# A change to a kernel

A Trainium2 kernel in raw Bass. Each change is traced through the code before it is run; then its result is given, and at the end why.

## The inputs

From the reference program:

~~~python
D_MODEL = 1024
BATCH = 1
SEQ = 512
DEPTH = 2
N_HEADS = 4
HEAD_DIM = D_MODEL // N_HEADS
BLOCK = 128
D_FF = 2816
N_EXPERTS = 8
TOP_K = 2
D_FF_EXPERT = D_FF // 4
PLE_DIM = 256
N_A = DEPTH // 2
N_B = DEPTH - N_A
N_DENSE = (DEPTH + 1) // 2
N_MOE = DEPTH // 2
DEEPNORM_ALPHA = (2.0 * DEPTH) ** 0.25
DEEPNORM_BETA = (8.0 * DEPTH) ** -0.25
FORGET_BIAS_INIT = 2.0
LN_EPS = 1e-5
kernel_name = "yoco_stickbreak_fox_moe_deepnorm"
_drawn_inputs = setup_inputs
def setup_inputs(seed: int = 0) -> dict:
    key = jax.random.key(seed)
    ks = jax.random.split(key, 20)
    d = D_MODEL
    f32 = jnp.float32
    sd = d ** -0.5
    beta = DEEPNORM_BETA
    nrm = lambda k, shape: jax.random.normal(k, shape, f32)
    x = nrm(ks[0], (BATCH, SEQ, d))
    p = nrm(ks[1], (DEPTH, BATCH, SEQ, PLE_DIM))
    qkv_col_scale = jnp.concatenate([jnp.ones((2 * d,), f32), jnp.full((d,), beta, f32)])
    a_w_qkv = nrm(ks[2], (N_A, d, 3 * d)) * sd * qkv_col_scale
    a_w_o = nrm(ks[3], (N_A, d, d)) * sd * beta
    kvf_col_scale = jnp.concatenate([jnp.ones((d,), f32), jnp.full((d,), beta, f32),
                                     jnp.ones((N_HEADS,), f32)])
    kvf_w = nrm(ks[4], (d, 2 * d + N_HEADS)) * sd * kvf_col_scale
    kvf_b_f = FORGET_BIAS_INIT + 0.1 * nrm(ks[5], (N_HEADS,))
    b_w_q = nrm(ks[6], (N_B, d, d)) * sd
    b_w_o = nrm(ks[7], (N_B, d, d)) * sd * beta
    ffn_w_gu = nrm(ks[8], (N_DENSE, d, 2 * D_FF)) * sd
    ffn_w_down = nrm(ks[9], (N_DENSE, D_FF, d)) * (D_FF ** -0.5) * beta
    moe_w_router = nrm(ks[10], (N_MOE, d, N_EXPERTS)) * sd
    moe_w_gu = nrm(ks[11], (N_MOE, N_EXPERTS, d, 2 * D_FF_EXPERT)) * sd
    moe_w_down = nrm(ks[12], (N_MOE, N_EXPERTS, D_FF_EXPERT, d)) * (D_FF_EXPERT ** -0.5) * beta
    ple_w_proj = nrm(ks[13], (DEPTH, PLE_DIM, d)) * (PLE_DIM ** -0.5) * beta
    ple_w_gate = nrm(ks[14], (DEPTH, d, d)) * sd
    ln_g = 1.0 + 0.02 * nrm(ks[15], (DEPTH, 2, d))
    ln_b = 0.02 * nrm(ks[16], (DEPTH, 2, d))
    return {"x": x, "p": p, "a_w_qkv": a_w_qkv, "a_w_o": a_w_o,
            "kvf_w": kvf_w, "kvf_b_f": kvf_b_f, "b_w_q": b_w_q, "b_w_o": b_w_o,
            "ffn_w_gu": ffn_w_gu, "ffn_w_down": ffn_w_down,
            "moe_w_router": moe_w_router, "moe_w_gu": moe_w_gu, "moe_w_down": moe_w_down,
            "ple_w_proj": ple_w_proj, "ple_w_gate": ple_w_gate,
            "ln_g": ln_g, "ln_b": ln_b}
def setup_inputs(seed=0):
    import zlib
    import numpy as np
    out = dict(_drawn_inputs(seed))
    spreads = {}
    factors = {'kvf_b_f': 64.0}
    for name, (base, spread) in spreads.items():
        noise = np.random.default_rng([zlib.crc32(name.encode()), seed]).standard_normal(out[name].shape)
        drawn = base * np.exp(spread * noise) if base else spread * noise
        out[name] = jnp.asarray(drawn.astype(out[name].dtype))
    for name, factor in factors.items():
        out[name] = (out[name] * factor).astype(out[name].dtype)
    return out
~~~

## The kernel

This version passes the check below. Parts that the changes do not touch are left out, as marked.

~~~python
from contextlib import ExitStack
import concourse.bass as bass
from concourse import mybir
F32 = mybir.dt.float32
R32 = mybir.dt.float32r
U32 = mybir.dt.uint32
I32 = mybir.dt.int32
ACT = mybir.ActivationFunctionType
ALU = mybir.AluOpType
AX = mybir.AxisListType
P = 128
SEQ = 512
D = 1024
KD = D // P
TT = SEQ // P
# ... lines 16 to 19 left out
KF = FF // P
NE = 8
FE = 704
FC = (3 * P, FE - 3 * P)
KE = -(-FE // P)
FE_LAST = FE - (KE - 1) * P
# ... lines 26 to 33 left out
RAW = 4
SPLIT = 2
DEEP = 4
CH = 1536
# ... lines 38 to 40 left out
PHASES = [
# ... lines 42 to 44 left out
    ("proj1", 4, KP * 256), ("moe", NE * 12, 4 * FC[0]), ("gate1", 8, KD * P),
# ... lines 46 to 70 left out
SLOTS = 6
# ... lines 72 to 77 left out
def out_bank(half, t, n):
    return half * (2 if n <= 2 else 4) + t
# ... lines 80 to 115 left out
def build(nc, x, p, a_w_qkv, a_w_o, kvf_w, kvf_b_f, b_w_q, b_w_o, ffn_w_gu, ffn_w_down,
          moe_w_router, moe_w_gu, moe_w_down, ple_w_proj, ple_w_gate, ln_g, ln_b, out):
    with ExitStack() as ctx:
# ... lines 119 to 129 left out
        def sem(name):
            return ctx.enter_context(nc.semaphore(name))
# ... lines 132 to 136 left out
        w_hi = [sb(f"w_hi{i}", [P, CH], R32) for i in range(SPLIT)]
        w_lo = [sb(f"w_lo{i}", [P, CH], R32) for i in range(SPLIT)]
        ring = raw + [at(f"ring{i}", [P, CH], F32, base + 6 * i * 1024) for i in range(SLOTS - RAW)]
# ... lines 140 to 188 left out
        G = (place[0] + 63) // 64 * 64
        KB = 1024
# ... lines 191 to 207 left out
        he = at("he", [P, TT, KE * P], F32, G + 16 * KB)
        het_hi = at("het_hi", [P, KE, SEQ], R32, G + 28 * KB)
        het_lo = at("het_lo", [P, KE, SEQ], R32, G + 40 * KB)
# ... lines 211 to 228 left out
        w_hi += [at(f"w_hi{i}", [P, CH], R32, G + (68 + 12 * (i - SPLIT)) * KB) for i in range(SPLIT, DEEP)]
        w_lo += [at(f"w_lo{i}", [P, CH], R32, G + (74 + 12 * (i - SPLIT)) * KB) for i in range(SPLIT, DEEP)]
# ... lines 231 to 242 left out
        gate_hi = w_hi + [at(f"gate_hi{i}", [P, 2 * 512], R32, lo_mem + 4 * i * KB) for i in range(RAW)]
        gate_lo = w_lo + [at(f"gate_lo{i}", [P, 2 * 512], R32, raw_mem + 6 * i * KB) for i in range(RAW)]
# ... lines 245 to 259 left out
        bank = [ctx.enter_context(nc.psum_tensor(f"bank{i}", [P, 512], F32)) for i in range(8)]
# ... lines 261 to 269 left out
        hi_ready = sem("hi_ready")
        lo_ready = sem("lo_ready")
# ... lines 272 to 302 left out
        masks = sem("masks")
        sp_ready = sem("sp_ready")
        sp_hi_ready = sem("sp_hi_ready")
        sp_lo_ready = sem("sp_lo_ready")
        tail_done = sem("tail_done")
        a_ready = sem("a_ready")
        a_hi_ready = sem("a_hi_ready")
        a_lo_ready = sem("a_lo_ready")
        mixed = sem("mixed")
        mix_hi = sem("mix_hi")
        mix_lo = sem("mix_lo")
        f_done = sem("f_done")
        f_split = sem("f_split")
        f_turned = sem("f_turned")
        f_step = sem("f_step")
        f_act = sem("f_act")
        c_done = sem("c_done")
        sides_ready = sem("sides_ready")
        side_step = sem("side_step")
        v_hi_ready = sem("v_hi_ready")
        v_ready = sem("v_ready")
        z2_done = sem("z2_done")
        max_ready = sem("max_ready")
        e_ready = sem("e_ready")
        inv_ready = sem("inv_ready")
        w_ready = sem("w_ready")
        w_turned = sem("w_turned")
        wt_hi_ready = sem("wt_hi_ready")
        wt_ready = sem("wt_ready")
        router_done = sem("router_done")
        logits_turned = sem("logits_turned")
        route_step = sem("route_step")
        gate_exp = sem("gate_exp")
        gate_step = sem("gate_step")
        slot_step = sem("slot_step")
        ranked = sem("ranked")
        slots_ready = sem("slots_ready")
        tiles_ready = sem("tiles_ready")
        rows_turned = sem("rows_turned")
        rows_copied = sem("rows_copied")
        projected = sem("projected")
        split_step = sem("split_step")
        one_hot = sem("one_hot")
        list_done = sem("list_done")
# ... lines 347 to 352 stand in the diff
        xg_hi_ready = sem("xg_hi_ready")
        xg_ready = sem("xg_ready")
        silu_ready = sem("silu_ready")
        he_ready = sem("he_ready")
        he_turned = sem("he_turned")
        het_hi_ready = sem("het_hi_ready")
        het_ready = sem("het_ready")
        banks_out = sem("banks_out")
        rows_stored = sem("rows_stored")
        y_stored = sem("y_stored")
        y_free = sem("y_free")
        y_loaded = [sem(f"y_loaded{t}") for t in range(4)]
        x_returned = [sem(f"x_returned{t}") for t in range(4)]
        y_first_loaded = [sem(f"y_first_loaded{t}") for t in range(4)]
        rows_loaded = sem("rows_loaded")
        x_scaled = sem("x_scaled")
        first_added = sem("first_added")
        second_added = sem("second_added")
        centre_ready = sem("centre_ready")
        gained = sem("gained")
        spread_ready = sem("spread_ready")
        root_ready = sem("root_ready")
        scale_ready = sem("scale_ready")
        x3_ready = sem("x3_ready")
        x3_turned = sem("x3_turned")
        x3_hi = sem("x3_hi")
        x3_lo = sem("x3_lo")
        gate_done = sem("gate_done")
        sig_ready = sem("sig_ready")
        gate_scaled = sem("gate_scaled")
        out_ready = sem("out_ready")
        def cols(w, c, n=P):
            return w.rearrange("(k p) n -> p k n", p=P)[:, :, bass.ds(c, n)]
        def view(slot, k):
            return raw[slot][:, :].rearrange("p (k n) -> p k n", k=k)
        def flat(slot, k, n):
            return ring[slot][:, 0:k * n].rearrange("p (k n) -> p k n", k=k)
        BUILT = 8
        CONSTS = 2
        block = ctx.enter_context(nc.Block())
        @block.sync
        def _(sp_eng):
            def slot_free(q, j):
                sp_eng.wait_ge(lo_ready, 4 * q + j - RAW + 1)
# ... lines 397 to 404 left out
            for part in range(4):
                f = slice(part * 256, (part + 1) * 256)
# ... lines 407 to 458 left out
            def raw_free(e, c):
                if c < RAW:
                    sp_eng.wait_ge(lo_ready, L0 - RAW + c + 1)
                elif c < SLOTS:
                    sp_eng.wait_ge(rows_copied, TT)
                e, c = (e, c - SLOTS) if c >= SLOTS else (e - 1, c + 12 - SLOTS)
                sp_eng.wait_ge(lo_ready, low_count(e, c))
            with experts(nc, sp_eng) as e:
                for c in range(8):
                    half, up, kh = c // 4, c // 2 % 2, c % 2
                    col = up * FE + half * FC[0]
                    if c == 3:
                        sp_eng.wait_ge(xg_loaded, 16 * TT)
                    src = moe_w_gu[0][bass.ds(e, 1), kh * 4 * P:(kh + 1) * 4 * P, col:col + FC[half]]
                    raw_free(e, c)
                    sp_eng.dma_start(flat(c % SLOTS, 4, FC[half]), src.rearrange("e (k p) n -> p (e k) n", p=P)
                                     ).then_inc(raw_loaded[c % SLOTS], 16)
                for c in range(4):
# ... lines 477 to 482 left out
                    if c >= 2:
                        src = moe_w_down[0][bass.ds(e, 1), (KE - 1) * P:FE, col:col + 512]
                        sp_eng.dma_start(ring[s][0:FE_LAST, 1024:1536], src.rearrange("e p n -> (e p) n")
                                         ).then_inc(last_loaded[c - 2], 16)
            def load_gate(c):
                if c < SLOTS:
                    raw_free(NE, c)
                else:
                    sp_eng.wait_ge(lo_ready, low_count(NE, c - RAW))
# ... lines 492 to 512 left out
            for t in range(TT):
                for h in range(2):
                    f = slice(h * 512, (h + 1) * 512)
# ... lines 516 to 587 left out
        def _(pe):
            def mm3(o, s_hi, s_lo, m_hi, m_lo, start, stop):
                pe.matmul(o, s_hi, m_hi, start=start, stop=False, skip_group_check=True)
                pe.matmul(o, s_hi, m_lo, start=False, stop=False, skip_group_check=True)
                return pe.matmul(o, s_lo, m_hi, start=False, stop=stop, skip_group_check=True)
            def weights(q, j):
                pe.wait_ge(lo_ready, 4 * q + j + 1)
            def gate_weights(c):
                pe.wait_ge(lo_ready, low_count(NE, c))
            def expert_weights(e, c):
                pe.wait_ge(lo_ready, low_count(e, c))
# ... lines 599 to 601 left out
            def tiles(name, m_hi, m_lo, ahead=0, slots=SPLIT, arriving=None, between={}, mixed_before=None):
                def step(q, i, j, last):
                    if arriving is not None and isinstance(i, int) and i == 0 and j < 2:
# ... lines 605 to 609 left out
                        for k in range(KD + LAG):
# ... lines 611 to 614 left out
                            for c, kk in ((0, k), (1, k - LAG)):
                                if 0 <= kk < KD:
                                    w = slice(kk * P, (kk + 1) * P)
                                    mm = mm3(bank[c][:, :], w_hi[c][:, w], w_lo[c][:, w], m_hi[:, kk, :], m_lo[:, kk, :],
                                             kk == 0, kk == KD - 1)
                                    if kk == KD - 1:
# ... lines 621 to 632 left out
                    for k in range(KD):
                        if mixed_before is not None and isinstance(i, int) and i == j == 0:
                            pe.wait_ge(mix_lo, mixed_before + k + 1)
                        w = slice(k * P, (k + 1) * P)
                        mm = mm3(bank[j][:, :], w_hi[j % slots][:, w], w_lo[j % slots][:, w], m_hi[:, k, :], m_lo[:, k, :],
# ... lines 638 to 642 left out
            def value_chunk(l, c):
# ... lines 644 to 646 left out
                for t in range(TT):
                    for k in range(4):
                        w, kk = slice(k * 256, (k + 1) * 256), c % 2 * 4 + k
                        mm = mm3(bank[4 + t // 2][:, t % 2 * 256:(t % 2 + 1) * 256], x_hi[:, kk, t * P:(t + 1) * P],
                                 x_lo[:, kk, t * P:(t + 1) * P], w_hi[c % 2][:, w], w_lo[c % 2][:, w],
                                 kk == 0 and t % 2 == 0, kk == KD - 1)
# ... lines 653 to 673 left out
            def embed_tile(name, j):
# ... lines 675 to 684 left out
                for k in range(KP):
                    w = slice(c + k * P, c + (k + 1) * P)
                    mm = mm3(bank[EMBED_BANK[name] + j][:, :], w_hi[s][:, w], w_lo[s][:, w],
                             pt_hi[0][:, k, :], pt_lo[0][:, k, :], k == 0, k == KP - 1)
                mm.then_inc(chunk_done, 1)
            def embed_rows(j):
                if j == 0:
                    pe.wait_ge(turned_lo, KD + 2 * KP)
                else:
                    pe.wait_ge(rows_copied, j + 1)
                weights(BASE["proj1"] // RAW, j)
                for t in range(TT):
                    for k in range(KP):
                        w, s = slice(k * 256, (k + 1) * 256), slice(t * P, (t + 1) * P)
                        mm = mm3(bank[PROJ_BANKS[j] + t // 2][:, t % 2 * 256:(t % 2 + 1) * 256], pt_hi[1][:, k, s],
                                 pt_lo[1][:, k, s], w_hi[j % 2][:, w], w_lo[j % 2][:, w], k == 0, k == KP - 1)
# ... lines 701 to 718 left out
            def scores_a(h):
                for g, n in enumerate(reversed(range(TT))):
# ... lines 721 to 725 left out
                    for d in range(DT):
                        f = DT * h + d
                        mm3(bank[g][:, 0:WID[n]], k_hi[:, f, n * P:(n + 1) * P], k_lo[:, f, n * P:(n + 1) * P],
# ... lines 729 to 747 left out
            def mix_a(h):
# ... lines 749 to 751 left out
                for d in range(DT):
                    c = slice(h * DH + d * P, h * DH + (d + 1) * P)
                    for n in range(TT):
                        if d == 0 and n % 2 == 0:
                            pe.wait_ge(v_ready, 2 * h + n // 2 + 1)
                        mm = mm3(bank[6 + d][:, n * P:], v_hi[:, n, c], v_lo[:, n, c], sp_part(h, n, 0), sp_part(h, n, 1),
# ... lines 758 to 774 left out
            def down_step(q, i, j, last):
# ... lines 776 to 778 left out
                for k in range(KF // 2):
                    w, kk = slice(k * P, (k + 1) * P), j % 2 * (KF // 2) + k
                    mm = mm3(bank[j // 2][:, :], w_hi[j % 2][:, w], w_lo[j % 2][:, w], h_hi[:, kk, :], h_lo[:, kk, :],
                             kk == 0, kk == KF - 1)
# ... lines 783 to 794 left out
            for k in range(KD):
                mm = mm3(bank[4][0:H, :], w_f_hi[:, k, :], w_f_lo[:, k, :], x_hi[:, k, :], x_lo[:, k, :], k == 0, k == KD - 1)
# ... lines 797 to 810 left out
            def scores_b(h):
                pe.wait_ge(sides_ready, h + 1)
                for m in range(TT):
# ... lines 814 to 817 left out
                    for d in range(DT):
                        f = DT * h + d
                        mm3(bank[m][:, 0:WB[m]], q_hi[:, f, m * P:(m + 1) * P], q_lo[:, f, m * P:(m + 1) * P],
# ... lines 821 to 832 left out
            def mix_b(h):
                pe.wait_ge(wt_ready, TT * (h + 1))
                pe.wait_ge(mix_lo, KD + DT * h)
                for d in range(DT):
                    c = slice(h * DH + d * P, h * DH + (d + 1) * P)
                    for n in range(TT):
                        if d == 0 and n % 2 == 0:
                            pe.wait_ge(v_ready, 2 * (H + h) + n // 2 + 1)
                        mm = mm3(bank[6 + d][:, n * P:], v_hi[:, n, c], v_lo[:, n, c], wt[:, n, DT * h, n * P:],
# ... lines 842 to 859 left out
            def turn_rows(t):
                if t == 0:
                    pe.wait_ge(projected, 1)
                if t == 3:
                    pe.wait_ge(rows_copied, 1)
# ... lines 865 to 877 left out
                mm = pe.matmul(bank[7][:, (m + 1) * NE:(TT + 1) * NE].rearrange("p (t e) -> p t e", e=NE), ones[:, :],
                               sel_any[:, m:m + 1, :].to_broadcast([P, TT - m, NE]), start=False, stop=m == TT - 1,
                               skip_group_check=True)
            mm.then_inc(ranked, 1)
            turn_rows(2)
            turn_rows(3)
            embed_rows(1)
            pe.wait_ge(slots_ready, 1)
            for s in range(2 * TT):
                c, t = s // TT, s % TT
                pe.wait_ge(one_hot, s + 1)
                mm = pe.matmul(bank[6][:, 0:SLOT_TILES], lane_hot[:, c, t, :], tile_hot[:, c, t, :],
                               start=s == 0, stop=s == 2 * TT - 1)
            mm.then_inc(list_done, 1)
            embed_rows(2)
            embed_rows(3)
            pe.wait_ge(tiles_ready, 1)
            def count(e):
                return pe.value_load(tiles_i[0:1, bass.ds(e, 1)], min_val=1, max_val=TT)
            def turn_tile(t):
                for k in range(KD):
                    mm = pe.transpose(bank[6 - t % 2 * 2 + k // 4][:, k % 4 * P:(k % 4 + 1) * P],
                                      xg[:, t, k * P:(k + 1) * P], ident[:, :])
                return mm
            def turn_first(e):
                pe.wait_ge(xg_loaded, 16 * TT * e + 16 * TT)
                turn_tile(0).then_inc(first_turned, 1)
            def turn_x(e, count_e):
                def body(n):
                    pe.wait_ge(first_turned, e + 1)
                    pe.nop().then_inc(xg_turned, share(0, n))
                    for t in range(1, n):
                        if t >= 2:
                            pe.wait_ge(xg_ready, TT * e + t - 1)
                        turn_tile(t).then_inc(xg_turned, share(t, n))
                by_tiles(pe, count_e, body)
            q0 = BASE["moe"] // RAW
            def first_half(t, c, e):
                half, up, kh = c // 4, c // 2 % 2, c % 2
                for k in range(4):
                    w, kk = slice(k * FC[half], (k + 1) * FC[half]), kh * 4 + k
                    mm = mm3(bank[4 * up + t][:, 0:FC[half]], x_hi[:, kk, t * P:(t + 1) * P],
                             x_lo[:, kk, t * P:(t + 1) * P], w_hi[c % DEEP][:, w], w_lo[c % DEEP][:, w],
                             kk == 0, kk == KD - 1)
                return mm
# ... lines 923 to 931 stand in the diff
                for t in range(n):
                    pe.wait_ge(he_ready, 8 * e + half * TT + t + 1)
                    for k in range(3):
                        mm = pe.transpose(bank[hidden_bank(half, t, n)][:, k * P:(k + 1) * P],
                                          he[:, t, (3 * half + k) * P:(3 * half + k + 1) * P], ident[:, :])
                    mm.then_inc(he_turned, share(t, n))
            def expert(e):
                here, after = count(e), count(e + 1)
                def body(n):
                    for c in range(8):
                        expert_weights(e, c)
                        if c == 0:
                            pe.wait_ge(xg_ready, TT * e + TT)
                            pe.wait_ge(banks_out, 8 * e + (4 if n <= 2 else 8))
                        if c == 2:
                            pe.wait_ge(banks_out, 8 * e + 8)
                        if c == 4:
                            pe.wait_ge(silu_ready, 8 * e + TT)
                        if c == 6 and n > 2:
                            pe.wait_ge(het_ready, 8 * e + TT)
                        for t in range(n):
                            mm = first_half(t, c, e)
                        mm.then_inc(chunk_done, 1)
                        if c == (5 if n <= 2 else 4):
                            turn_hidden(e, 0, n)
                    expert_weights(e, 8)
                    if n <= 2:
                        pe.wait_ge(het_ready, 8 * e + TT)
                    pe.wait_ge(silu_ready, 8 * e + 2 * TT)
                    for t in range(n):
                        mm = second_half(t, 0, n)
                    mm.then_inc(chunk_done, 1)
                    turn_hidden(e, 1, n)
                    if n <= 2:
                        expert_weights(e, 9)
                        for t in range(n):
                            mm = second_half(t, 1, n)
                        mm.then_inc(chunk_done, 1)
                    if n > 2:
                        pe.wait_ge(het_ready, 8 * e + 2 * TT)
                    turn_first(e + 1)
                    pe.wait_ge(het_ready, 8 * e + 2 * TT)
                    turn_x(e + 1, after)
                    for c in range(2 if n <= 2 else 1, 4):
                        expert_weights(e, 8 + c)
# ... lines 977 to 1012 left out
            for t in range(TT):
                for h in range(2):
                    if t >= 2:
                        pe.wait_ge(sig_ready, 2 * (t - 2) + h + 1)
                    for c in range(4):
# ... lines 1018 to 1023 left out
                        for kk in range(2):
                            w, k = slice(kk * 512, (kk + 1) * 512), 2 * c + kk
                            mm = mm3(bank[t % 2 * 2 + h][:, :], turned3_hi[t % 2][:, k, :], turned3_lo[t % 2][:, k, :],
# ... lines 1027 to 1029 left out
        def _(act):
            def split_hi(q, j, n, last64=None):
# ... lines 1032 to 1034 left out
                if last64 is None:
                    act.copy(w_hi[j % 2][:, 0:n], raw[j][:, 0:n]).then_inc(hi_ready, 1)
                else:
                    act.wait_ge(last_loaded[j // 2], last64)
                    act.copy(w_hi[j % 2][:, 0:1024], raw[j][:, 0:1024])
                    act.copy(w_hi[j % 2][0:FE_LAST, 1024:1536], raw[j][0:FE_LAST, 1024:1536]).then_inc(hi_ready, 1)
# ... lines 1041 to 1046 left out
            def deep_ahead(q, i, j):
                if 4 * i + j + DEEP - 1 < COUNT["gate1"]:
# ... lines 1049 to 1051 left out
                    act.copy(w_hi[c % DEEP][:, 0:SIZE["gate1"]], raw[c % RAW][:, 0:SIZE["gate1"]]).then_inc(hi_ready, 1)
# ... lines 1053 to 1063 left out
            def value_hi(l, g):
                for b in range(2):
# ... lines 1066 to 1069 left out
                    act.copy(v_hi[:, 2 * b:2 * b + 2, g * 256:(g + 1) * 256],
                             bank[4 + b][:, :].rearrange("p (t n) -> p t n", t=2)).then_inc(v_hi_ready, 1)
            def embed_hi(name, j):
                s, c = embed_place(name, j)
                act.wait_ge(raw_loaded[j], 16 * (BASE[name] // RAW + 1))
                act.copy(w_hi[s][:, c:c + 256], raw[j][:, 0:256]).then_inc(hi_ready, 1)
            def next_hi(name, j, done):
                act.wait_ge(raw_loaded[j], 16 * (BASE[name] // RAW + 1))
                act.wait_ge(chunk_done, done)
                act.copy(w_hi[j][:, 0:SIZE[name]], raw[j][:, 0:SIZE[name]]).then_inc(hi_ready, 1)
# ... lines 1080 to 1090 left out
            def project_out(j):
                act.wait_ge(chunk_done, BASE["proj0"] + 2 * j + 2)
                for s in range(2):
                    op = act.copy(proj[:, 4 + 2 * j + s, :], bank[2 * j + s][:, :])
# ... lines 1095 to 1144 left out
            def turned_p(layer):
                for k in range(KP):
                    act.wait_ge(turned, KD + 1 + KP * layer + k + 1)
                    act.copy(pt_hi[layer][:, k, :], bank[6 + k][:, :]).then_inc(turned_hi, 1)
            def embedded_hi(k):
                act.wait_ge(embedded, k + 1)
                act.copy(x_hi[:, k, :], x_exact[:, k, :]).then_inc(affine, 1)
# ... lines 1152 to 1169 left out
            for k in range(KD):
                act.wait_ge(turned, k + 1)
                act.copy(x_hi[:, k, :], bank[4 + k % 4][:, :]).then_inc(turned_hi, 1)
# ... lines 1173 to 1176 left out
            def mix_high(l, h):
                act.wait_ge(mixed, KD * l + DT * (h + 1))
                for d in range(DT):
                    act.copy(q_hi[:, DT * h + d, :], bank[6 + d][:, :]).then_inc(mix_hi, 1)
            act.preload_act_table_set("natural_log_exp_and_others")
            for h in range(H):
# ... lines 1183 to 1198 left out
                act.copy(narrow[h][0][:, :], sp_narrow[h][:, :]).then_inc(sp_hi_ready, 1)
                act.wait_ge(sp_ready, 2 * h + 2)
                act.copy(wide[h][0][:, :], sp_wide[:, :]).then_inc(sp_hi_ready, 1)
# ... lines 1202 to 1212 left out
            def gu_step(q, i, j, last):
# ... lines 1214 to 1224 left out
                act.copy(h_hi[:, m, :], h_tmp[j // 2][:, :]).then_inc(out_hi, 2)
# ... lines 1226 to 1243 left out
            def turned_b(h, m):
                act.wait_ge(w_turned, TT * h + m + 1)
                src = bank[m][:, 0:WB[m]].rearrange("p (n t) -> p n t", t=P)
                act.copy(wt[:, 0:m + 1, DT * h, m * P:(m + 1) * P], src).then_inc(wt_hi_ready, 1)
# ... lines 1248 to 1260 left out
            mix_high(1, H - 1)
            residual_hi("o1", 2)
            norm(2)
            q_proj = BASE["proj1"] // RAW
            def rows_out(j):
                act.wait_ge(chunk_done, BASE["proj1"] + j + 1)
                for s in range(2):
                    op = act.copy(proj_tok[:, 2 * s:2 * s + 2, j * 256:(j + 1) * 256],
                                  bank[PROJ_BANKS[j] + s][:, :].rearrange("p (t n) -> p t n", t=2))
                op.then_inc(projected, 1)
            ahead("proj1", q_proj, 1, False)
            rows_out(0)
            for t in range(TT):
                act.wait_ge(rows_turned, t + 1)
                act.copy(x_rows[:, t, 0:512], bank[ROW_BANKS[t]][:, :])
                act.copy(x_rows[:, t, 512:1024], bank[ROW_BANKS[t] + 1][:, :]).then_inc(rows_copied, 1)
                if t % 2:
                    act.wait_ge(rows_copied, t + 1)
                    for s in (t - 1, t):
                        act.dma_start(x_dram[s * P:(s + 1) * P, :], x_rows[:, s, :]).then_inc(rows_stored, 16)
            act.wait_ge(route_step, 4)
            act.activation(g_exp[:, :], g_diff[:, :], ACT.Exp).then_inc(gate_exp, 1)
            ahead("proj1", q_proj, 2, False)
            rows_out(1)
            ahead("proj1", q_proj, 3, True)
            rows_out(2)
            rows_out(3)
            q0 = BASE["moe"] // RAW
            act.wait_ge(tiles_ready, 1)
            def count(e):
                return act.value_load(tiles_i[0:1, bass.ds(e, 1)], min_val=1, max_val=TT)
            def x_high(e, count_e):
                def body(n):
                    for t in range(n):
                        if t:
                            act.wait_ge(xg_turned, TT * e + t + 1)
                        else:
                            act.wait_ge(first_turned, e + 1)
                        for b in range(2):
                            op = act.copy(x_hi[:, 4 * b:4 * b + 4, t * P:(t + 1) * P],
                                                bank[6 - t % 2 * 2 + b][:, :].rearrange("p (k t) -> p k t", t=P))
                        op.then_inc(xg_hi_ready, share(t, n))
                by_tiles(act, count_e, body)
            def deep_hi(e, c):
                e, c = (e, c) if c < 12 else (e + 1, c - 12)
# ... lines 1306 to 1317 stand in the diff
                    act.copy(het_hi[:, 3 * half:3 * half + 3, t * P:(t + 1) * P],
                             bank[hidden_bank(half, t, n)][:, 0:3 * P].rearrange("p (k t) -> p k t", t=P)
                             ).then_inc(het_hi_ready, share(t, n))
            def until_turned(e, count_e):
                def body(n):
                    for c in range(10):
                        deep_hi(e, c + DEEP - 1)
                        if c in (1, 5):
                            half = c // 4
                            act.wait_ge(chunk_done, 4 * q0 + 12 * e + c + 1)
                            for t in range(n):
                                act.activation(he[:, t, half * FC[0]:half * FC[0] + FC[half]],
                                               bank[t][:, 0:FC[half]], ACT.Silu).then_inc(silu_ready, share(t, n))
                        if c in (5 if n <= 2 else 4, 8):
                            hidden_hi(e, c // 8, n)
                by_tiles(act, count_e, body)
            def second_product(e, count_e):
                def body(n):
                    for c in range(2, 4):
                        deep_hi(e, 8 + c + DEEP - 1)
                        act.wait_ge(chunk_done, 4 * q0 + 12 * e + 8 + c + 1)
                        if c == 2:
                            act.wait_ge(y_free, e + 1)
                        for t in range(n):
                            act.copy(y_tok[t][:, c % 2 * 512:(c % 2 + 1) * 512],
                                     bank[out_bank(c % 2, t, n)][:, :]).then_inc(banks_out, share(t, n))
                    if n > 2:
                        act.wait_ge(y_free, e + 2)
                        act.copy(settled[:, :], eps[:, :])
                by_tiles(act, count_e, body)
            act.wait_ge(rows_stored, 16 * TT)
            act.wait_ge(chunk_done, 4 * q0)
            deep_hi(0, 1)
            act.activation(x_back[0][:, :], x_rows[:, 0, :], ACT.Copy, scale=ALPHA).then_inc(x_scaled, 1)
            x_high(0, count(0))
# ... lines 1353 to 1358 stand in the diff
                until_turned(e, here)
                x_high(e + 1, after)
                second_product(e, here)
            def gate_high(c):
                s, n = c if c < SLOTS else c - RAW, SIZE["gate1"]
                act.wait_ge(raw_loaded[s], 16 * ((L0 // RAW if s < RAW else 0) + 12 // SLOTS * NE + (1 if c < SLOTS else 2)))
                if c == RAW - 1:
                    act.wait_ge(chunk_done, BASE["gate1"])
                else:
                    act.wait_ge(xg_ready, TT * NE + TT)
                act.copy(gate_hi[c][:, 0:n], ring[s][:, 0:n]).then_inc(hi_ready, 1)
            def spread(t):
                act.wait_ge(centre_ready, t + 1)
                act.activation(x_back[t][:, :], y_two[:, t, :], ACT.Square, bias=row_stats[:, 1, t:t + 1],
                               accum_out=row_stats[:, 2, t:t + 1]).then_inc(spread_ready, 1)
                act.wait_ge(spread_ready, t + 1)
                act.activation(row_stats[:, 3, t:t + 1], row_stats[:, 2, t:t + 1], ACT.Sqrt, bias=eps[:, 0:1], scale=1.0 / D
                               ).then_inc(root_ready, 1)
            def turned3_high(t):
                for h in range(2):
                    act.wait_ge(x3_turned, 2 * t + h + 1)
                    if t >= 2:
                        act.wait_ge(gate_done, 2 * (t - 1))
                    act.copy(turned3_hi[t % 2][:, 4 * h:4 * h + 4, :],
                             bank[4 + t % 2 * 2 + h][:, :].rearrange("p (k t) -> p k t", t=P)).then_inc(x3_hi, 1)
            def sigmoid(t):
                for h in range(2):
                    act.wait_ge(gate_done, 2 * t + h + 1)
                    act.activation(x_back[t][:, h * 512:(h + 1) * 512], bank[t % 2 * 2 + h][:, :], ACT.Sigmoid
                                   ).then_inc(sig_ready, 1)
            def scale_x(t):
                act.wait_ge(x_returned[t], 16)
                act.activation(x_back[t][:, :], x_back[t][:, :], ACT.Copy, scale=ALPHA).then_inc(x_scaled, 1)
            gate_high(3)
            gate_high(4)
            gate_high(5)
            act.preload_act_table_set("sqrt_and_others")
            spread(0)
            turned3_high(0)
            scale_x(1)
            gate_high(6)
            gate_high(7)
            spread(1)
            scale_x(2)
# ... lines 1403 to 1413 left out
        def _(dve):
            def minus(dst, a, b):
                return dve.tensor_tensor(dst, a, b, ALU.subtract)
            def split_lo(q, j, n, last64=False):
                dve.wait_ge(hi_ready, 4 * q + j + 1)
                if last64:
                    minus(w_lo[j % 2][:, 0:1024], raw[j][:, 0:1024], w_hi[j % 2][:, 0:1024].bitcast(F32))
                    minus(w_lo[j % 2][0:FE_LAST, 1024:1536], raw[j][0:FE_LAST, 1024:1536],
                          w_hi[j % 2][0:FE_LAST, 1024:1536].bitcast(F32)).then_inc(lo_ready, 1)
                else:
                    minus(w_lo[j % 2][:, 0:n], raw[j][:, 0:n], w_hi[j % 2][:, 0:n].bitcast(F32)).then_inc(lo_ready, 1)
# ... lines 1425 to 1430 left out
            def deep_ahead(q, i, j):
                if 4 * i + j + DEEP - 1 < COUNT["gate1"]:
                    c, n = 4 * q + j + DEEP - 1, SIZE["gate1"]
                    dve.wait_ge(hi_ready, c + 1)
                    minus(w_lo[c % DEEP][:, 0:n], raw[c % RAW][:, 0:n], w_hi[c % DEEP][:, 0:n].bitcast(F32)
                          ).then_inc(lo_ready, 1)
# ... lines 1437 to 1450 left out
            def value_lo(l, g):
                c = slice(g * 256, (g + 1) * 256)
# ... lines 1453 to 1471 left out
            def embed_lo(name, j):
                s, c = embed_place(name, j)
                dve.wait_ge(hi_ready, BASE[name] + j + 1)
                minus(w_lo[s][:, c:c + 256], raw[j][:, 0:256], w_hi[s][:, c:c + 256].bitcast(F32)).then_inc(lo_ready, 1)
# ... lines 1476 to 1493 left out
            def norm(n):
# ... lines 1495 to 1497 left out
                for k in range(KD):
                    minus(x_exact[:, k, :], x_exact[:, k, :], bank[MEAN_BANK[n]][:, :]).then_inc(centred, 1)
# ... lines 1500 to 1536 left out
            def embedded_lo(k):
                dve.wait_ge(affine, KD + k + 1)
                minus(x_lo[:, k, :], x_exact[:, k, :], x_hi[:, k, :].bitcast(F32)).then_inc(x_ready, 1)
# ... lines 1540 to 1588 left out
            for h in range(H):
# ... lines 1590 to 1599 left out
                for g, (part, full) in enumerate(((narrow[h], sp_narrow[h]), (wide[h], sp_wide))):
                    dve.wait_ge(sp_hi_ready, 2 * h + g + 1)
                    minus(part[1][:, :], full[:, :], part[0][:, :].bitcast(F32)).then_inc(sp_lo_ready, 1)
                if h:
                    mix_low(h - 1)
                for g, (part, lo, hi) in enumerate(((narrow[h], SEQ, TRI), (wide[h], 0, SEQ))):
# ... lines 1606 to 1610 left out
                    minus(part[1][:, :], ln_a[:, lo:hi], part[0][:, :].bitcast(F32)).then_inc(a_lo_ready, 1)
# ... lines 1612 to 1617 left out
            def gu_step(q, i, j, last):
# ... lines 1619 to 1625 left out
                minus(h_lo[:, m, :], t[:, :], h_hi[:, m, :].bitcast(F32)).then_inc(drained, 2)
# ... lines 1627 to 1632 left out
            minus(w_f_lo[:, :, :], w_f[:, :, :], w_f_hi[:, :, :].bitcast(F32)).then_inc(f_split, 1)
# ... lines 1634 to 1650 left out
            def gate_lows():
# ... lines 1652 to 1656 left out
                for g in range(4):
                    op = minus(log_f[:, :, 32 * g:32 * g + H], f_pre[:, :, :], f_abs[:, :, :])
# ... lines 1659 to 1684 left out
            def turned_b(h, m):
                dve.wait_ge(wt_hi_ready, TT * h + m + 1)
                src = bank[m][:, 0:WB[m]].rearrange("p (n t) -> p n t", t=P)
                t = slice(m * P, (m + 1) * P)
# ... lines 1689 to 1719 left out
            minus(g_diff[:, :], top[:, :, 1], top[:, :, 0]).then_inc(route_step, 1)
# ... lines 1721 to 1747 left out
                dve.tensor_reduce(slot_f[:, c, :], sel[:, c, :, :], AX.X, ALU.add)
            dve.scalar_tensor_tensor(out=tiles_f[0][:, 0:NE], in0=counts, scalar=3.0 * P, in1=tiles_f[1][:, 0:NE],
                                     op0=ALU.is_gt, op1=ALU.add).then_inc(slot_step, 1)
            dve.wait_ge(slot_step, 4)
            dve.tensor_copy(slot_i[:, :, :], slot_f[:, :, :]).then_inc(slots_ready, 1)
            dve.tensor_copy(tiles_i[:, :], tiles_f[0][:, :]).then_inc(tiles_ready, 1)
            dve.wait_ge(slots_ready, 1)
            dve.tensor_scalar(part_i[0][:, :, :], slot_i[:, :, :], P - 1, None, ALU.bitwise_and)
            dve.tensor_scalar(part_i[1][:, :, :], slot_i[:, :, :], 7, None, ALU.logical_shift_right).then_inc(split_step, 1)
            dve.wait_ge(split_step, 1)
            for i in range(2):
                op = dve.tensor_copy(part_f[i][:, :, :], part_i[i][:, :, :])
            op.then_inc(split_step, 1)
            dve.wait_ge(split_step, 2)
            dve.scalar_tensor_tensor(out=place_d[:, :, :], in0=place_f[:, :, :], scalar=-2.0 * SEQ, in1=part_f[0][:, :, :],
                                     op0=ALU.add, op1=ALU.subtract).then_inc(split_step, 1)
            dve.wait_ge(split_step, 3)
            dve.wait_ge(built, BUILT + 3)
            for c in range(2):
                for t in range(TT):
                    dve.tensor_scalar(tile_hot[:, c, t, :], tile_ids[:, :], part_f[1][:, c, t:t + 1], place_d[:, c, t:t + 1],
                                      ALU.is_equal, ALU.mult)
                    dve.tensor_scalar(lane_hot[:, c, t, :], lane_ids[:, :], part_f[0][:, c, t:t + 1], None, ALU.is_equal
                                      ).then_inc(one_hot, 1)
            def read_list():
                dve.wait_ge(list_done, 1)
                dve.tensor_scalar(place_c[:, :], bank[6][:, 0:SLOT_TILES], spare[:, 0:1], None, ALU.add).then_inc(list_step, 1)
                dve.wait_ge(list_step, 1)
                dve.tensor_copy(place_i[:, :], place_c[:, :])
                for i in range(2):
                    op = dve.tensor_scalar(past[i][:, :], place_c[:, :], float(SEQ * (i + 1)), -float(SEQ), ALU.is_ge, ALU.mult)
                op.then_inc(list_step, 1)
                dve.wait_ge(list_step, 2)
                dve.tensor_tensor(past[0][:, :], past[0][:, :], past[1][:, :], ALU.add).then_inc(list_step, 1)
                dve.wait_ge(list_step, 3)
                dve.tensor_tensor(token_i[:, :], past[0][:, :], place_c[:, :], ALU.add).then_inc(list_ready, 1)
            read_list()
            ahead("proj1", q_proj, 2, False)
            dve.wait_ge(gate_exp, 1)
            dve.tensor_scalar(g_sum[:, :], g_exp[:, :], 1.0, None, ALU.add).then_inc(gate_step, 1)
            dve.wait_ge(gate_step, 1)
            dve.reciprocal(g_one[:, :], g_sum[:, :]).then_inc(gate_step, 1)
            dve.wait_ge(gate_step, 2)
            dve.tensor_tensor(g_two[:, :], g_exp[:, :], g_one[:, :], ALU.mult).then_inc(gate_step, 1)
            ahead("proj1", q_proj, 3, True)
# ... lines 1793 to 1798 stand in the diff
                def body(n):
                    for t in range(n):
                        dve.wait_ge(xg_hi_ready, TT * e + t + 1)
                        for b in range(2):
                            k, s = slice(4 * b, 4 * b + 4), slice(t * P, (t + 1) * P)
                            op = low(x_lo[:, k, s], bank[6 - t % 2 * 2 + b][:, :].rearrange("p (k t) -> p k t", t=P),
                                     x_hi[:, k, s])
                        op.then_inc(xg_ready, share(t, n))
                by_tiles(dve, count_e, body)
            def deep_lo(e, c):
# ... lines 1809 to 1820 stand in the diff
                    dve.wait_ge(het_hi_ready, 8 * e + half * TT + t + 1)
                    low(het_lo[:, k, s], bank[hidden_bank(half, t, n)][:, 0:3 * P].rearrange("p (k t) -> p k t", t=P), het_hi[:, k, s]
                        ).then_inc(het_ready, share(t, n))
            def until_turned(e, count_e):
                def body(n):
                    for c in range(9):
                        deep_lo(e, c + DEEP - 1)
                        if c in (3, 7):
                            half = c // 4
                            dve.wait_ge(chunk_done, 4 * q0 + 12 * e + c + 1)
                            for t in range(n):
                                o = he[:, t, half * FC[0]:half * FC[0] + FC[half]]
                                dve.wait_ge(silu_ready, 8 * e + half * TT + t + 1)
                                dve.tensor_tensor(o, o, bank[4 + t][:, 0:FC[half]], ALU.mult).then_inc(he_ready, share(t, n))
                        if c in (5 if n <= 2 else 4, 8):
                            turned_lo_parts(e, c // 8, n)
                by_tiles(dve, count_e, body)
            deep_lo(0, 1)
            x_low(0, count(0))
            deep_lo(0, 2)
            with experts(nc, dve) as e:
                here, after = count(e), count(e + 1)
                until_turned(e, here)
                x_low(e + 1, after)
                for c in (12, 13, 14):
                    deep_lo(e, c)
            def gate_low(c):
                n = SIZE["gate1"]
                dve.wait_ge(hi_ready, BASE["gate1"] + c + 1)
                if c >= RAW:
                    dve.wait_ge(lo_ready, low_count(NE, c - RAW))
                minus(gate_lo[c][:, 0:n], ring[c if c < SLOTS else c - RAW][:, 0:n], gate_hi[c][:, 0:n].bitcast(F32)).then_inc(lo_ready, 1)
            def combine(t):
                dve.wait_ge(y_first_loaded[t], 16)
                dve.wait_ge(x_scaled, t + 1)
                dve.scalar_tensor_tensor(out=y_one[:, t, :], in0=y_one[:, t, :], scalar=g_one[:, t:t + 1],
                                         in1=x_back[t][:, :], op0=ALU.mult, op1=ALU.add).then_inc(first_added, 1)
                dve.wait_ge(first_added, t + 1)
                dve.wait_ge(y_loaded[t], 16)
                dve.scalar_tensor_tensor(out=y_two[:, t, :], in0=y_two[:, t, :], scalar=g_two[:, t:t + 1],
                                         in1=y_one[:, t, :], op0=ALU.mult, op1=ALU.add, accum_out=row_stats[:, 0, t:t + 1]
                                         ).then_inc(second_added, 1)
                dve.wait_ge(second_added, t + 1)
                dve.tensor_scalar(row_stats[:, 1, t:t + 1], row_stats[:, 0, t:t + 1], -1.0 / D, None, ALU.mult
                                  ).then_inc(centre_ready, 1)
# ... lines 1866 to 1869 left out
            def finish_norm(t):
# ... lines 1871 to 1874 left out
                for h in range(2):
                    f = slice(h * 512, (h + 1) * 512)
# ... lines 1877 to 1883 left out
            def output(t):
                for h in range(2):
                    f = slice(h * 512, (h + 1) * 512)
# ... lines 1887 to 1931 left out
~~~

## The check

Each version is built for the chip and then run in the instruction-level simulator with its race detector on. The run must end, and the outputs must be finite and agree with the reference within bounds. A version can fail by a data race, a semaphore race, a deadlock, NaN or inf, wrong values, a read of memory that it has not written, or a refusal by the build. The simulator fills memory that was never written with NaN and refuses most reads of bytes that still belong to an earlier tile. The race detector takes semaphore waits and drains, with what follows from them, as order. Queue order serves between TensorE's matmuls and transposes, except in the row-tile case below; on another engine it does not order a compute instruction's write after an earlier compute instruction's read, whatever the distance. It also counts as data races, when nothing orders them, two engines on one PSUM bank and 32-partition quadrant, reads included; two matmuls from different row tiles of one tiling mode into one bank and quadrant; and two Pool instructions in which different Q7 cores both read or both write the same 16 partitions, the cores being counted from each operand's start partition. A wait on an engine's compute instruction covers its earlier compute instructions. Most reads of SBUF or PSUM bytes last written under another tensor's name are refused, padding included.

## Change 1, to the kernel above

~~~diff
--- before.py
+++ after.py
@@ -347,6 +347,7 @@
         list_step = sem("list_step")
         list_ready = sem("list_ready")
         indexed = sem("indexed")
+        padded = sem("padded")
         xg_loaded = sem("xg_loaded")
         first_turned = sem("first_turned")
         xg_turned = sem("xg_turned")
@@ -923,9 +924,9 @@
             def second_half(t, c, n):
                 for k in range(3):
                     kk = c // 2 * 3 + k
-                    r, w = (FE_LAST if kk == KE - 1 else P), slice(k * 512, (k + 1) * 512)
-                    mm = mm3(bank[out_bank(c % 2, t, n)][:, :], het_hi[0:r, kk, t * P:(t + 1) * P],
-                             het_lo[0:r, kk, t * P:(t + 1) * P], w_hi[c][0:r, w], w_lo[c][0:r, w],
+                    w = slice(k * 512, (k + 1) * 512)
+                    mm = mm3(bank[out_bank(c % 2, t, n)][:, :], het_hi[:, kk, t * P:(t + 1) * P],
+                             het_lo[:, kk, t * P:(t + 1) * P], w_hi[c][:, w], w_lo[c][:, w],
                              kk == 0, kk == KE - 1)
                 return mm
             def turn_hidden(e, half, n):
@@ -1306,12 +1307,10 @@
                 j, s = c % DEEP, ring[c % SLOTS]
                 act.wait_ge(raw_loaded[c % SLOTS], 16 * slot_loads(e, c))
                 act.wait_ge(chunk_done, L0 + 12 * e + c + 1 - DEEP)
-                n = 4 * FC[c // 4] if c < 8 else (1536, 1024)[(c - 8) // 2]
-                op = act.copy(w_hi[j][:, 0:n], s[:, 0:n])
                 if c in (10, 11):
                     act.wait_ge(last_loaded[c - 10], 16 * e + 16)
-                    op = act.copy(w_hi[j][0:FE_LAST, 1024:1536], s[0:FE_LAST, 1024:1536])
-                op.then_inc(hi_ready, 1)
+                n = 4 * FC[c // 4] if c < 8 else 1536
+                act.copy(w_hi[j][:, 0:n], s[:, 0:n]).then_inc(hi_ready, 1)
             def hidden_hi(e, half, n):
                 for t in range(n):
                     act.wait_ge(he_turned, 8 * e + half * TT + t + 1)
@@ -1353,6 +1352,7 @@
             act.wait_ge(x_scaled, 1)
             deep_hi(0, 2)
             act.nop().then_inc(banks_out, 8)
+            act.wait_ge(padded, 2)
             act.preload_act_table_set("silu_and_others")
             with experts(nc, act) as e:
                 here, after = count(e), count(e + 1)
@@ -1793,6 +1793,9 @@
             q0 = BASE["moe"] // RAW
             for t in range(TT):
                 dve.memset(he[:, t, FE:], 0.0)
+            dve.wait_ge(rows_copied, TT)
+            for s in (4, 5):
+                dve.memset(ring[s][FE_LAST:, 4 * FC[1]:], 0.0).then_inc(padded, 1)
             def count(e):
                 return dve.value_load(tiles_i[0:1, bass.ds(e, 1)], min_val=1, max_val=TT)
             def x_low(e, count_e):
@@ -1809,12 +1812,8 @@
                 e, c = (e, c) if c < 12 else (e + 1, c - 12)
                 j, s = c % DEEP, ring[c % SLOTS]
                 dve.wait_ge(hi_ready, L0 + 12 * e + c + 1)
-                n = 4 * FC[c // 4] if c < 8 else (1536, 1024)[(c - 8) // 2]
-                op = minus(w_lo[j][:, 0:n], s[:, 0:n], w_hi[j][:, 0:n].bitcast(F32))
-                if c in (10, 11):
-                    op = minus(w_lo[j][0:FE_LAST, 1024:1536], s[0:FE_LAST, 1024:1536],
-                               w_hi[j][0:FE_LAST, 1024:1536].bitcast(F32))
-                op.then_inc(lo_ready, 1)
+                n = 4 * FC[c // 4] if c < 8 else 1536
+                minus(w_lo[j][:, 0:n], s[:, 0:n], w_hi[j][:, 0:n].bitcast(F32)).then_inc(lo_ready, 1)
             def turned_lo_parts(e, half, n):
                 for t in range(n):
                     k, s = slice(3 * half, 3 * half + 3), slice(t * P, (t + 1) * P)
~~~

### Trace

1. The diff, hunk by hunk.
   - A semaphore `padded` is added.
   - PE `second_half` drops the row limit `r`. All k-tiles now read 128 partitions of `het_hi`, `het_lo`, `w_hi[c]` and `w_lo[c]`.
   - ACT `deep_hi` makes one copy. Its width is 1536 for every c >= 8, and the `last_loaded` wait now precedes it.
   - ACT waits `padded` >= 2 before the expert loop.
   - DVE waits `rows_copied` >= TT, then zeroes `ring[4]` and `ring[5]` at rows 64 and up, columns 1280 and up, each +1 on `padded`.
   - DVE `deep_lo` makes one subtraction, width 1536 for c >= 8.

2. Constants. FE = 704, KE = 6, FE_LAST = 704 - 640 = 64, FC = (384, 320). The k-tile kk = 5 holds 64 real rows. It is met in `second_half` with c = 2 or 3 and k = 2, so w = 1024:1536, from chunks 10 and 11. Their ring slots are 10 % 6 = 4 and 11 % 6 = 5, and their deep slots are 2 and 3, which match `w_hi[c]` with c = 2, 3.

3. Who writes the newly read bytes, rows 64:128, columns 1024:1536 of `ring[4]` and `ring[5]`? The chunks that land in slot 4 are c = 4 and 10; in slot 5, c = 5 and 11. Chunks 4 and 5 have half = 1, so `flat(..., 4, 320)` fills columns 0:1280 on all 128 partitions with finite weights. The row-limited load of `last_loaded` writes rows 0:64 of columns 1024:1536 only. What is left is rows 64:128, columns 1280:1536, and 4 * FC[1] = 1280 is exactly where the memset begins. All 512 columns are therefore written under the `ring` name, and nothing printed in the expert loop overwrites the zero corner, so it serves all eight experts.

4. Do leftover weights in columns 1024:1280 alter the product? They meet rows 64:128 of `het_hi` and `het_lo` at kk = 5. Those rows are the transpose of `he[:, t, 704:768]`, because `turn_hidden` takes `(3 * half + k) * P` = 640:768 for half 1, k = 2. `dve.memset(he[:, t, FE:], 0.0)` zeroes these columns, while SiLU and the multiply write only 0:384 and 384:704. The copy and `low` move all partitions of the bank, so het's rows are 0 in both halves for as long as `he[:, t, 704:768]` stays zero. Zero times a finite weight, in all three products of `mm3`, adds nothing. Could the weight be NaN? Step 3 leaves no unwritten byte, and `w_lo` is a finite difference.

5. Ordering of the memset before its readers. The first ACT read is `deep_hi(0, 10)`, issued in `until_turned` at c = 7; before the loop only chunks 1 and 2 are printed. `act.wait_ge(padded, 2)` stands before the loop, and two memsets add 1 each, so value 2 means both are done. The DVE read in `deep_lo(0, 10)` is a same-engine read after write, which the Trainium skill's VectorE page says is not made safe by the DRAIN. It waits `hi_ready` for chunk 10, which ACT raises after passing `padded`, so a semaphore chain covers it. No other increment of `padded` exists, so the wait has one reading.

6. Memset against the DMAs into the same slots. SP's load of chunk 4 touches columns 0:1280, and chunk 10 touches 0:1024 plus rows 0:64 of 1024:1536. The memset covers rows 64:128 of 1280:1536. The rectangles are disjoint, so even the loads issued at the same time by SP share no byte with it.

7. Memset against the former tenant of that memory. `ring[4]` and `ring[5]` lie at `base` and `base + 6144`, contiguous 6 KiB slots. The lines that name the tenant are left out. SP's own `raw_free(0, 4)` and `(0, 5)` ask only for `rows_copied` >= TT before overwriting the same slots, and the DVE wait is that one. Through ACT's `rows_turned` wait it also covers the transposes on PE. A second tenant confined to the last 1 KiB of slot 5 is not shown by any printed line.

8. Can the new waits hang? DVE reaches `rows_copied` after `ahead("proj1", q_proj, 3, True)`; ACT's four `rows_copied` increments stand before its own `ahead(..., 2, ...)` and need turn_rows on PE. PE issues `turn_rows(3)` before the list matmuls, whose `list_done` DVE has already awaited. So the wait is met early. ACT's `padded` wait needs DVE to pass only this memset pair, which precedes `deep_lo(0, 1)` and needs nothing from ACT after the wait. No cycle forms.

9. Merged copy in `deep_hi`, e = 0, c = 10. Waits: `raw_loaded[4]`, `chunk_done` for chunk 6 (c + 1 - DEEP = 7), then `last_loaded[0]` >= 16. Both loads of the chunk are landed before the single copy. Chunk 4's earlier load into slot 4 is also landed, since its own `raw_loaded` wait came first and SP refills only after `low_count(0, 4)`. SP issues the `last_loaded` DMA without waiting on that copy, so moving the wait forward costs time only.

10. Write after read on `w_hi[2]` and `w_lo[2]`, now over rows 64:128 of 1024:1536. The former user is chunk 6, columns to 1280, and `chunk_done` 7 closes it for ACT; DVE follows by `hi_ready`. The next expert's chunk 4 overwrites columns 1024:1280 of slot 4, newly read by chunk 10. `raw_free(e, 4)` goes to `low_count(e - 1, 10)`, raised by the sole full-width subtraction, itself after the ACT copy's `hi_ready`. The read is covered; for a middle expert the counts shift by 12.

11. Increment counts. `hi_ready` and `lo_ready` still rise once per chunk, as the old code attached one increment to the last `op`. Chunks 8 and 9 stay at 1536 and c < 8 is unchanged. Consequently `low_count` keeps its meaning.

12. Legality. The memset starts at partition 64 with 64 partitions, fp32 in SBUF. Matmul operands have 128 rows on both sides and 512 output columns, one 2 KiB bank. Full-height tiles also remove the former mix of 64-row and 128-row matmuls in a bank. No memory is added.

13. Weighing. The riskiest new access is the full-height read of rows 64:128 of the slots; it is closed by the memset at 1280, the 1280-wide loads of chunks 4 and 5, and `act.wait_ge(padded, 2)`. The small remaining risk is the unprinted tenant of slot 5's tail. The forecast is that the version passes.

Verdict before the run: it passes the check (chance of passing: 91 in 100).

### Result

The version passed the check. It also gave the right result on a Trainium2 chip.

## Why change 1 passed

A near version read memory that it had not written, or went out of bounds:

~~~text
RuntimeError: Attempt to read data for sbuf tensor ring0_60 (id: 17) accessed memory that's potentially conflicting with
  - x_exact_49 (line 122, 
~~~

From that version to this one:

~~~diff
--- before.py
+++ after.py
@@ -348,4 +348,5 @@
         list_ready = sem("list_ready")
         indexed = sem("indexed")
+        padded = sem("padded")
         xg_loaded = sem("xg_loaded")
         first_turned = sem("first_turned")
@@ -1352,4 +1353,5 @@
             deep_hi(0, 2)
             act.nop().then_inc(banks_out, 8)
+            act.wait_ge(padded, 2)
             act.preload_act_table_set("silu_and_others")
             with experts(nc, act) as e:
@@ -1792,4 +1794,7 @@
             for t in range(TT):
                 dve.memset(he[:, t, FE:], 0.0)
+            dve.wait_ge(rows_copied, TT)
+            for s in (4, 5):
+                dve.memset(ring[s][FE_LAST:, 4 * FC[1]:], 0.0).then_inc(padded, 1)
             def count(e):
                 return dve.value_load(tiles_i[0:1, bass.ds(e, 1)], min_val=1, max_val=TT)
~~~

The change makes `deep_hi`, `deep_lo` and `second_half` read all 128 rows of columns 1024:1536 for chunks 10 and 11, which sit in `ring[4]` and `ring[5]`. The `last_loaded` loads fill only `FE_LAST` = 64 of those rows. Chunks 4 and 5 write columns 0 to 1280 (4 * 320) on every row, so rows 64:128 of columns 1280:1536 have no writer under the ring's name except the new `dve.memset(ring[s][FE_LAST:, 4 * FC[1]:], 0.0)`.

The near version lacks those memsets, the `rows_copied` wait before them and ACT's `padded` wait, and its run was refused: a read of `ring0` met bytes that conflict with `x_exact`. `ring{i}` follows the `RAW` = 4 raw slots in the list `ring`, so `ring0` is `ring[4]`; the reader is likely ACT's copy for chunk 10. The check's rule, that most reads of bytes last written under another tensor's name are refused, padding included, decides the case.

One line holds the passing version: the memset writes the corner under the ring's name. `dve.wait_ge(rows_copied, TT)` stands after the former use and `act.wait_ge(padded, 2)` before the copy, though DVE's earlier `list_done` wait and ACT's `chunk_done` wait for chunk 10 already give these two orders. The stale rows in 1024:1280 are finite weights and meet zeros for as long as columns 704:768 of `he`, which `dve.memset(he[:, t, FE:], 0.0)` clears, stay zero.

The trace in hindsight. The forecast was right. Step 3 decided it, by finding that the uncovered corner begins at column 1280 and that the memset starts there; step 5 gave the order through `padded`. Step 7 left the former tenant open because those lines are left out; the message names `x_exact` for `ring0`, and the clean run shows the `rows_copied` wait sufficed, for slot 5 as well. Step 7 is false where it says that `raw_free(0, 4)` and `(0, 5)` "ask only for `rows_copied` >= TT": the last line of `raw_free` also waits for `lo_ready` at `low_count(-1, 10)` and `low_count(-1, 11)`, a wait that the DVE line does not repeat. In step 9, "SP issues the `last_loaded` DMA without waiting on that copy" rests in part on left-out SP lines in the `for c in range(4)` loop; the run, which ended, supports it.

To carry over. When a partial-height copy of a ring slot is widened to full height, map which rows and columns every load of that slot writes, and check that the remaining corner is written under the slot's own name, after the former tenant's last use and before the first wide read.
